# A change to a kernel

A Trainium2 kernel in raw Bass for eight cores. Each change is traced through the code before it is run; then its result is given, and at the end why.

## The inputs

From the reference program:

~~~python
D_MODEL = 1024
BATCH = 8
SEQ = 2048
DEPTH = 1
DEC_BATCH = 32
DEC_SEQ = 32
PAST_LEN = 2048
CHUNK = 64
D_MIX = D_MODEL
RET_WIDTH = D_MIX // 2
RET_HEADS = 4
RET_DK = RET_WIDTH // RET_HEADS
RET_DV = RET_WIDTH // RET_HEADS
RET_ROPE_BASE = 10000.0
ATT_WIDTH = D_MIX - RET_WIDTH
ATT_HEADS = 8
ATT_DH = ATT_WIDTH // ATT_HEADS
ATT_ROT = ATT_DH // 4
IDX_HEADS = 8
IDX_DH = 64
IDX_ROT = IDX_DH // 4
TOPK_MAX = 256
ROPE_THETA = 500000.0
Q_BLOCK = 128
D_FF = 2816
LN_EPS = 1e-5
ALPHA = (2.0 * DEPTH) ** 0.25
BETA = (8.0 * DEPTH) ** -0.25
NEG = -1e30
IN_SIZES = (RET_WIDTH, RET_WIDTH, RET_HEADS * RET_DV, RET_HEADS * RET_DV,
            ATT_WIDTH, ATT_WIDTH, ATT_WIDTH, IDX_HEADS * IDX_DH, IDX_DH, IDX_HEADS)
IN_BETA = (1.0, 1.0, BETA, 1.0, 1.0, 1.0, BETA, 1.0, 1.0, 1.0)
D_IN = sum(IN_SIZES)
F32 = jnp.float32
def setup_inputs(seed: int = 0) -> dict:
    key = jax.random.key(seed)
    ks = jax.random.split(key, 32)
    nrm = jax.random.normal
    d_in_scale = jnp.asarray(np.concatenate([np.full((s,), b, np.float32) for s, b in zip(IN_SIZES, IN_BETA)]))
    return {
        'x_prompt': nrm(ks[0], (BATCH, SEQ, D_MODEL), F32),
        'x_sample': nrm(ks[1], (DEC_BATCH, DEC_SEQ, D_MODEL), F32),
        'c_prompt': nrm(ks[2], (BATCH, D_MODEL), F32),
        'c_sample': nrm(ks[3], (DEC_BATCH, D_MODEL), F32),
        'cache_k': nrm(ks[4], (DEPTH, DEC_BATCH, PAST_LEN, ATT_HEADS, ATT_DH), F32),
        'cache_v': nrm(ks[5], (DEPTH, DEC_BATCH, PAST_LEN, ATT_HEADS, ATT_DH), F32),
        'cache_idx_k': nrm(ks[6], (DEPTH, DEC_BATCH, PAST_LEN, IDX_DH), F32),
        'state_ret': nrm(ks[7], (DEPTH, DEC_BATCH, RET_HEADS, RET_DK, RET_DV), F32),
        'w_cond': nrm(ks[8], (DEPTH, D_MODEL, 9 * D_MODEL), F32) * (0.1 * D_MODEL ** -0.5),
        'b_cond': nrm(ks[9], (DEPTH, 9 * D_MODEL), F32) * 0.01,
        'ffn1_w_gate': nrm(ks[10], (DEPTH, D_MODEL, D_FF), F32) * D_MODEL ** -0.5,
        'ffn1_w_up': nrm(ks[11], (DEPTH, D_MODEL, D_FF), F32) * D_MODEL ** -0.5,
        'ffn1_w_down': nrm(ks[12], (DEPTH, D_FF, D_MODEL), F32) * (BETA * D_FF ** -0.5),
        'ln1_g': 1.0 + 0.02 * nrm(ks[13], (DEPTH, D_MODEL), F32),
        'ln1_b': 0.02 * nrm(ks[14], (DEPTH, D_MODEL), F32),
        'w_in': nrm(ks[15], (DEPTH, D_MODEL, D_IN), F32) * (D_MODEL ** -0.5) * d_in_scale,
        'w_out': nrm(ks[16], (DEPTH, D_MIX, D_MODEL), F32) * (BETA * D_MIX ** -0.5),
        'ln2_g': 1.0 + 0.02 * nrm(ks[17], (DEPTH, D_MODEL), F32),
        'ln2_b': 0.02 * nrm(ks[18], (DEPTH, D_MODEL), F32),
        'ffn2_w_gate': nrm(ks[19], (DEPTH, D_MODEL, D_FF), F32) * D_MODEL ** -0.5,
        'ffn2_w_up': nrm(ks[20], (DEPTH, D_MODEL, D_FF), F32) * D_MODEL ** -0.5,
        'ffn2_w_down': nrm(ks[21], (DEPTH, D_FF, D_MODEL), F32) * (BETA * D_FF ** -0.5),
        'ln3_g': 1.0 + 0.02 * nrm(ks[22], (DEPTH, D_MODEL), F32),
        'ln3_b': 0.02 * nrm(ks[23], (DEPTH, D_MODEL), F32),
    }
~~~

## The kernel

This version passes the check below. Parts that the changes do not touch are left out, as marked.

~~~python
import contextlib
import itertools
import numpy as np
import concourse.bass as bass
import concourse.mybir as mybir
from concourse.bass_utils import run_bass_kernel_spmd
F32 = mybir.dt.float32
BF16 = mybir.dt.bfloat16
AF = mybir.ActivationFunctionType
ALU = mybir.AluOpType
NT = 17
D = 1024
DFF = 2816
NFC = 22
DIN = 4168
ALPHA = 2.0 ** 0.25
# ... lines 17 to 43 left out
    for kind in range(2):
# ... lines 45 to 83 left out
OUT_SHAPES = {
    "y": [NT * 128, D], "newk": [NT * 128, 512], "newv": [NT * 128, 512], "newik": [NT * 128, 64],
# ... lines 86 to 93 stand in the diff
    "p2_ld", "pa_sb", "pc_sb", "pg_ps", "pv_ps", "q_ld", "q_st", "rc_ld", "rl_r", "rl_v", "rl_x", "rp_p", "rp_v", "rr_p",
    "rr_v", "rt_a", "rt_ps", "rx_ps", "rx_sb", "s0_ld", "s0_st", "s0_v", "s0b", "s32", "sbf", "sc_ps", "sg", "silu", "sn_ld",
    "sn_st", "st0", "st1", "st2", "st3", "st_out", "stm", "th", "thr", "tp_ps", "tp_sb", "up_ps", "vaug", "vs0", "vs1",
# ... lines 97 to 102 left out
    A = {}
    for n, s in IN_SHAPES.items():
        A[n] = nc.dram_tensor(n, s, F32, kind="ExternalInput").ap()
    for n, s in CONST_SHAPES.items():
        A[n] = nc.dram_tensor("k_" + n, s, F32, kind="ExternalInput").ap()
    for n, s in OUT_SHAPES.items():
        A[n] = nc.dram_tensor(n, s, F32, kind="ExternalOutput").ap()
# ... lines 110 to 127 left out
def _emit(nc, A, es0):
    pe, act, dve, pool, sp = nc.tensor, nc.scalar, nc.vector, nc.gpsimd, nc.sync
    s = {n: es0.enter_context(nc.semaphore(n)) for n in SEM_NAMES}
    serial = itertools.count()
    def sb(es, name, shape, dt=F32):
        return es.enter_context(nc.sbuf_tensor("s%d_%s" % (next(serial), name), shape, dt))
    def ps(es, name, shape, dt=F32):
        return es.enter_context(nc.psum_tensor("p%d_%s" % (next(serial), name), shape, dt))
    identf = sb(es0, "identf", [128, 128])
    identb = sb(es0, "identb", [128, 128], BF16)
    MODT = sb(es0, "MODT", [128, 72, 5])
# ... lines 139 to 141 left out
    X2S = nc.dram_tensor("x2s_scratch", [NT * 128, D], F32).ap()
    ORS = nc.dram_tensor("ors_scratch", [NT, 128, 512], BF16).ap()
    QTS = nc.dram_tensor("qts_scratch", [NT, 128, 512], BF16).ap()
# ... lines 145 to 156 stand in the diff
        with contextlib.ExitStack() as es:
            c5 = sb(es, "c5", [5, D])
            sc = sb(es, "sc", [5, D], BF16)
            scT = sb(es, "scT", [128, 8, 5], BF16)
            bcn = sb(es, "bcn", [72, 128])
            bT = sb(es, "bT", [128, 72])
            WC = [sb(es, "WC%d" % i, [128, 8, D], BF16) for i in range(2)]
            tps = ps(es, "tps", [128, 8, 8], BF16)
            bps = ps(es, "bps", [128, 72])
# ... lines 166 to 171 left out
            def cond_pool():
                for j in range(9):
                    if j >= 2:
                        pool.wait_ge(s["c_mps"], 8 * (j - 1))
                    pool.dma_start(out=WC[j % 2][:], in_=wc_v[:, :, j * D:(j + 1) * D]).then_inc(s[wcs[j % 2]], 16)
# ... lines 177 to 198 stand in the diff
                        for kc in range(8):
                            i = pe.matmul(mps[:, j * 8 + c, :], lhsT=WC[j % 2][:, kc, c * 128:(c + 1) * 128], rhs=scT[:, kc, :],
                                          start=(kc == 0), stop=(kc == 7))
                        i.then_inc(s["c_mps"], 1)
# ... lines 203 to 209 stand in the diff
                    dve.tensor_scalar_add(out=MODT[:, j * 8:(j + 1) * 8, :], in0=MODT[:, j * 8:(j + 1) * 8, :],
                                          scalar1=1.0).then_inc(s["c_modt"], 1)
                for j in (2, 5, 8):
                    dve.tensor_scalar(out=MODT[:, j * 8:(j + 1) * 8, :], in0=MODT[:, j * 8:(j + 1) * 8, :], scalar1=1.0,
                                      scalar2={2: 0.5, 5: 1.0, 8: 0.25}[j], op0=ALU.add, op1=ALU.mult).then_inc(s["c_modt"], 1)
# ... lines 215 to 221 left out
    def post_dve(P, t, q, yps, T, st, mv):
        kind = 0 if t < 16 else 1
        if q >= 2:
            dve.wait_ge(s["x_new"], q - 1)
        for half in range(2):
# ... lines 227 to 233 left out
        for half in range(2):
# ... lines 235 to 253 left out
        sp.dma_start(out=P["LNG"][:], in_=A[lng].partition_broadcast(128)).then_inc(s["ln_ldg"], 16)
        sp.dma_start(out=P["LNB"][:], in_=A[lnb].partition_broadcast(128)).then_inc(s["ln_ldb"], 16)
    def gate_pe(k, banks, GROW, SEL):
        jg = (2, 5, 8)[k]
        for half in range(2):
# ... lines 259 to 268 left out
        for half in range(2):
# ... lines 270 to 275 left out
        P["GB"] = sb(es, "GB", [128, 2, D])
# ... lines 277 to 286 left out
            WD = sb(es, "WD", [128, NFC, D], BF16)
            WG = [sb(es, "WG%d" % i, [128, 8, 256], BF16) for i in range(2)]
            WU = [sb(es, "WU%d" % i, [128, 8, 256], BF16) for i in range(2)]
            xmT = sb(es, "xmT", [128, 8, 768], BF16)
            H = sb(es, "H", [128, NFC, 768], BF16)
# ... lines 292 to 450 left out
    def mix_stage(P, K):
        WO, kT, Vaug, ikT2, IWA = K["WO"], K["kT"], K["Vaug"], K["ikT2"], K["IW"]
        with contextlib.ExitStack() as es:
# ... lines 454 to 512 left out
            def g_done(e, name, p):
                n = gu[(name, p)]
                e.wait_ge(s[gsb[n % 2]], n // 2 + 1)
# ... lines 516 to 790 left out
            def mix_pool():
# ... lines 792 to 809 left out
                for r in range(1, NT + 2):
# ... lines 811 to 820 left out
                    if b == 8:
                        pool.wait_ge(s["s0_st"], 64)
                        pool.wait_ge(s["op_ps"], 1)
# ... lines 824 to 832 stand in the diff
                        pool.tensor_scalar(out=hve[:], in0=hmv[:, :, 1], scalar1=LN_EPS, scalar2=None, op0=ALU.add).then_inc(s["hr"], 1)
                        pool.wait_ge(s["hr"], 2 * c + 1)
                        pool.wait_ge(s["orb"], 2 * (c - 1)) if c >= 2 else None
                        pool.tensor_tensor(out=hrs[c % 2][:], in0=hve[:], in1=MHALF[:], op=ALU.pow).then_inc(s["hr"], 1)
# ... lines 837 to 933 left out
    def core_stage(P, K):
        WO, kT, Vaug, ikT2, IWA = K["WO"], K["kT"], K["Vaug"], K["ikT2"], K["IW"]
        with contextlib.ExitStack() as es:
# ... lines 937 to 943 left out
            MT = sb(es, "MT", [128, 16, 128], BF16)
# ... lines 945 to 950 left out
# ... lines 951 to 957 stand in the diff
            LN = {n: sb(es, n, [128, D]) for n in ("LNG", "LNB", "LNG3", "LNB3")}
            SR = sb(es, "SR", [128, NFC * D], BF16)
# ... lines 960 to 974 stand in the diff
            G = [ps(es, "G%d" % i, [128, 512]) for i in range(2)]
# ... lines 976 to 990 left out
# ... lines 991 to 999 stand in the diff
# ... lines 1000 to 1015 left out
            class Uses:
                def __init__(self):
# ... lines 1018 to 1033 stand in the diff
                    i = pe.transpose(Gb[u.g % 2][0:128, q, 0:src.shape[0]], src, identb[0:src.shape[0], 0:src.shape[0]])
# ... lines 1035 to 1040 stand in the diff
            def g_dve(u, dst, n):
                dve.wait_ge(s["gg_ps"], u.g + 1)
                dve.tensor_copy(out=dst, in_=Gb[u.g % 2][:, 0:n, :] if n > 1 else Gb[u.g % 2][:, 0, :]).then_inc(s[gsb[u.g % 2]], 1)
                u.g += 1
# ... lines 1045 to 1202 left out
                    dve.tensor_reduce(out=BS[:, 0:1], in_=MX[p % 2][:, 0:nch], axis=mybir.AxisListType.X, op=ALU.max).then_inc(s["bq"], 1)
                    dve.tensor_reduce(out=BS[:, 1:2], in_=x[:, 0:320], axis=mybir.AxisListType.X, op=ALU.min).then_inc(s["bq"], 1)
                    dve.wait_ge(s["bq"], b + 2)
                    dve.tensor_tensor(out=BS[:, 2:3], in0=BS[:, 0:1], in1=BS[:, 1:2], op=ALU.subtract).then_inc(s["bq"], 1)
# ... lines 1207 to 1209 left out
                    dve.tensor_scalar(out=HK[:], in0=POW2[:], scalar1=BS[:, 2:3], scalar2=None, op0=ALU.mult).then_inc(s["bq"], 1)
                    dve.wait_ge(s["bq"], b + 4)
                    dve.tensor_tensor(out=BS[:, 3:4], in0=BS[:, 1:2], in1=HK[:, 0:1], op=ALU.add).then_inc(s["bq"], 1)
# ... lines 1213 to 1222 left out
                            dve.tensor_tensor(out=BS[:, 7:8], in0=BS[:, 3:4], in1=HK[:, it + 1:it + 2], op=ALU.subtract).then_inc(s["bq"], 1)
# ... lines 1224 to 1341 left out
            def s2m_act(p, u):
# ... lines 1343 to 1355 left out
                    return
# ... lines 1357 to 1366 stand in the diff
                t = SEQ[p]
                units, m0 = steps_of(t), u.m
                for step in range(len(units) + 3):
                    if step < len(units):
# ... lines 1371 to 1376 left out
                        act.activation(out=ev, in_=wv, func=AF.Exp, scale=0.125).then_inc(s["w_sb"], 1)
# ... lines 1378 to 1380 left out
                u.s2_w[p] = u.w
# ... lines 1382 to 1388 stand in the diff
                            g_dve(u, MTs[:, j0:j0 + 4, :], 4)
# ... lines 1390 to 1393 left out
                    u.mt[p] = u.g
# ... lines 1395 to 1407 stand in the diff
                    g_done(dve, n)
# ... lines 1409 to 1429 left out
                        dve.tensor_tensor(out=ev, in0=ev, in1=bc(MT[:, j:j + nk, :], 2, [128, nk, 4, 128]), op=ALU.mult).then_inc(s["mk"], 1)
# ... lines 1431 to 1522 left out
            def s2s_act(b, u):
                for n5 in range(5):
                    nk = 4 if n5 < 4 else 1
                    kv = 4 * b + n5
                    if nk == 4:
                        for k in range(4):
                            if k % 2 == 0:
                                if kv >= 2:
# ... lines 1531 to 1536 stand in the diff
                    if nk == 4:
# ... lines 1538 to 1543 left out
                    act.activation(out=ev, in_=wv, func=AF.Exp, scale=0.125).then_inc(s["w_sb"], 1)
                    u.m += 1
# ... lines 1546 to 1551 stand in the diff
                u.g += 1
                u.ots[b] = u.g
                yield
            def s2s_dve(b, u):
# ... lines 1556 to 1563 left out
                late = None
                for n5 in range(5):
                    nk = 4 if n5 < 4 else 1
                    kv = 4 * b + n5
                    if nk == 4:
                        for k in range(4):
                            if k == 0 and late:
                                mask(*late)
                                late = None
# ... lines 1573 to 1640 left out
            def rb_pe(p, u):
# ... lines 1642 to 1656 left out
                for half in range(2):
                    g_free(u)
                    for c in range(8):
                        lhs = OR[:, c, :] if c < 4 else (OTs if p == 0 else OT)[:, c - 4, :]
# ... lines 1661 to 1666 stand in the diff
                yield
                yield
                for half in range(2):
                    pe.wait_ge(s["rl_x"], 4 * k + 4)
                    g_free(u)
                    for q in range(4):
                        kc = 4 * half + q
# ... lines 1674 to 1678 left out
                u.rb += 1
                yield
            def rb_dve(p, u):
# ... lines 1682 to 1718 stand in the diff
                u.rb += 1
                yield
            def rb_pool(p, u):
                k = u.rb
                m = mv[k % 2]
                if p:
                    u.g += 1
# ... lines 1726 to 1739 stand in the diff
                yield
# ... lines 1741 to 1757 left out
            def rb_act(p, u):
                k = u.rb
                late_act(u)
                if p:
                    if k:
                        act.wait_ge(s["gg_ps"], u.yl)
                    g_act(u, OT[:], 4)
                    u.ot[p] = u.g
# ... lines 1766 to 1776 stand in the diff
                    late_act(u)
                    if half == 0 and k:
                        act.wait_ge(s["xm_st"], 16 * k)
                    act.wait_ge(s["gg_ps"], u.g + 1)
                    for q in range(4):
                        kc = 4 * half + q
                        for (m, c0, c1) in seq_cols(SEQ[p]):
                            i = act.activation(out=XMo[:, kc, c0:c1], in_=G[u.g % 2][:, q * 128 + c0:q * 128 + c1], func=AF.Identity,
                                               scale=MODT[:, 56 + kc, m:m + 1], bias=MODT[:, 48 + kc, m:m + 1])
# ... lines 1786 to 1791 left out
            def rb_sp(p, u):
# ... lines 1793 to 1818 left out
                g_done(sp, u.g - 1)
                g_done(sp, u.g - 2)
                sp.dma_start(out=XMS[t], in_=XMo[:].rearrange("p a b -> p (a b)")).then_inc(s["xm_st"], 16)
# ... lines 1822 to 1836 stand in the diff
                return 7.0 * k[0] + 3.2 * k[1] + (19000 if k[1] > 256 else 0) + 7.6 * k[2] + 3000
            FSTEPS, done = [], 0
            for r in range(NT + 3):
# ... lines 1840 to 1842 left out
                else:
# ... lines 1844 to 1976 stand in the diff
                    pool.wait_ge(s["f_r"], 2 * q + 2)
                    pool.tensor_scalar(out=m[:, 3:4], in0=m[:, 0:1], scalar1=m[:, 2:3], scalar2=-1.0,
                                       op0=ALU.mult, op1=ALU.mult).then_inc(s["f_x"], 1)
                    pool.wait_ge(s["f_x"], 4 * q + 1)
                    pool.tensor_scalar(out=x[:], in0=x[:], scalar1=m[:, 2:3], scalar2=m[:, 3:4], op0=ALU.mult, op1=ALU.add).then_inc(s["f_x"], 1)
                    pool.wait_ge(s["f_x"], 4 * q + 2)
                    pool.tensor_tensor(out=x[:], in0=x[:], in1=LN["LNG3"][:], op=ALU.mult).then_inc(s["f_x"], 1)
                    pool.wait_ge(s["f_x"], 4 * q + 3)
                    pool.tensor_tensor(out=x[:], in0=x[:], in1=LN["LNB3"][:], op=ALU.add).then_inc(s["f_x"], 1)
                wd_v = A["f2d"].rearrange("(c p) n -> p c n", p=128)
                pool.wait_ge(s["gg_ps"], u.g)
# ... lines 1988 to 2004 stand in the diff
                    yield
            def ff_sp(u):
# ... lines 2007 to 2016 left out
                def store_y(q):
                    t = tile_of(q)
                    sp.wait_ge(s["f_x"], 4 * q + 4)
                    sp.dma_start(out=A["y"][t * 128:(t + 1) * 128, :], in_=XF[q % 2][:]).then_inc(s[fys[q % 2]], 16)
                    if q + 2 < NT:
# ... lines 2022 to 2057 stand in the diff
                for _ in range(4):
# ... lines 2059 to 2242 left out
~~~

## The check

Each version is built for the chip and then run in the instruction-level simulator with its race detector on. The run must end, and the outputs must be finite and agree with the reference within bounds. A version can fail by a data race, a semaphore race, a deadlock, NaN or inf, wrong values, a read of memory that it has not written, or a refusal by the build. The simulator fills memory that was never written with NaN and refuses most reads of bytes that still belong to an earlier tile.

## Change 1, to the kernel above

~~~diff
--- before.py
+++ after.py
@@ -86,8 +86,8 @@
     "stp": [4, 128, 128], "sts": [4, 4, 128, 128],
 }
 SEM_NAMES = (
-    "ac_ld", "bis", "bq", "c_bc", "c_bps", "c_bt", "c_c5", "c_eps", "c_idb", "c_idf", "c_ld", "c_modt", "c_mps", "c_sct",
-    "c_silu", "c_tps", "c_wc0", "c_wc1", "ci_ld0", "ci_ld1", "cn_ld", "dg_ps", "diag", "f_r", "f_v", "f_x", "fin", "fs",
+    "ac_ld", "bis", "bq", "c_bc", "c_bps", "c_c5", "c_eps", "c_idf", "c_ld", "c_modt", "c_mps", "c_act",
+    "c_tps", "c_wc0", "c_wc1", "ci_ld0", "ci_ld1", "cn_ld", "dg_ps", "diag", "f_r", "f_v", "f_x", "fin", "fs", "ge_fr0", "ge_fr1", "ge_m",
     "fs_st", "ga_sb", "gb_ps", "gb_sb", "gbl", "gbs", "gc_sb", "gg_ps", "gr_ps", "gr_sb", "gu_a", "gu_b", "h", "hn", "hr",
     "hr_c", "i_sb", "iq_ld0", "iq_ld1", "iq_st", "ks0", "ks1", "ks2", "ln_g", "ln_ldb", "ln_ldg", "ln_nm", "ln_r", "ln_v",
     "mk", "mnew", "neg", "nk_st0", "nk_st1", "nv_st", "on", "ones", "ones2", "op_ps", "or_ld", "or_st0", "or_st1", "orb",
@@ -145,12 +145,12 @@
     IQS = nc.dram_tensor("iqs_scratch", [NT, 128, 512], BF16).ap()
     XMS = nc.dram_tensor("xms_scratch", [NT, 128, D], BF16).ap()
     GBS = nc.dram_tensor("gbs_scratch", [128, D], F32).ap()
-    FGS = nc.dram_tensor("fgs_scratch", [11, 128, 4096], BF16).ap()
+    FGS = nc.dram_tensor("fgs_scratch", [22, 128, 2048], BF16).ap()
     SNS = nc.dram_tensor("sns_scratch", [128, 1160], BF16).ap()
     sp.dma_start(out=identf[:], in_=A["ident_f"]).then_inc(s["c_idf"], 16)
     sp.dma_start(out=ROWM[:], in_=A["rowm"]).then_inc(s["c_ld"], 16)
     act.wait_ge(s["c_idf"], 16)
-    act.copy(out=identb[:], in_=identf[:]).then_inc(s["c_idb"], 1)
+    act.copy(out=identb[:], in_=identf[:]).then_inc(s["c_act"], 1)
     pool.memset(mhalf[:], -0.5).then_inc(s["c_eps"], 1)
     pool.wait_ge(s["c_eps"], 1)
     def cond_stage():
@@ -177,22 +177,22 @@
                 pool.wait_ge(s["c_modt"], 7)
             def cond_act():
                 act.wait_ge(s["c_c5"], 16)
-                act.activation(out=sc[:], in_=c5[:], func=AF.Silu).then_inc(s["c_silu"], 1)
+                act.activation(out=sc[:], in_=c5[:], func=AF.Silu).then_inc(s["c_act"], 1)
                 act.wait_ge(s["c_tps"], 1)
-                act.copy(out=scT[:], in_=tps[:, :, 0:5]).then_inc(s["c_sct"], 1)
+                act.copy(out=scT[:], in_=tps[:, :, 0:5]).then_inc(s["c_act"], 1)
                 act.wait_ge(s["c_bps"], 1)
-                act.copy(out=bT[:], in_=bps[:]).then_inc(s["c_bt"], 1)
+                act.copy(out=bT[:], in_=bps[:]).then_inc(s["c_act"], 1)
                 act.wait_ge(s["c_modt"], 7)
             def cond_pe():
-                pe.wait_ge(s["c_idb"], 1)
-                pe.wait_ge(s["c_silu"], 1)
+                pe.wait_ge(s["c_act"], 1)
+                pe.wait_ge(s["c_act"], 2)
                 for kc in range(8):
                     i = pe.transpose(tps[:, kc, 0:5], sc[:, kc * 128:(kc + 1) * 128], identb[0:5, 0:5])
                 i.then_inc(s["c_tps"], 1)
                 pe.wait_ge(s["c_idf"], 16)
                 pe.wait_ge(s["c_bc"], 16)
                 pe.transpose(bps[:], bcn[:], identf[0:72, 0:72]).then_inc(s["c_bps"], 1)
-                pe.wait_ge(s["c_sct"], 1)
+                pe.wait_ge(s["c_act"], 3)
                 for j in range(9):
                     pe.wait_ge(s[wcs[j % 2]], 16 * (j // 2 + 1))
                     for c in range(8):
@@ -203,7 +203,7 @@
                 pe.wait_ge(s["c_modt"], 7)
             def cond_dve():
                 dve.wait_ge(s["c_mps"], 72)
-                dve.wait_ge(s["c_bt"], 1)
+                dve.wait_ge(s["c_act"], 4)
                 dve.tensor_tensor(out=MODT[:], in0=mps[:], in1=bc(bT[:], 2, [128, 72, 5]), op=ALU.add).then_inc(s["c_modt"], 1)
                 dve.wait_ge(s["c_modt"], 1)
                 for j in (1, 4, 7):
@@ -824,9 +824,10 @@
                         pool.dma_start(out=WO[:], in_=A["w_out"].rearrange("(kc p) n -> p kc n", p=128)).then_inc(s["wo"], 16)
                     if 2 <= b < 13:
                         for i, w in enumerate(("f2g", "f2u")):
-                            pool.dma_start(out=FGS[b - 2][:, 2048 * i:2048 * (i + 1)].rearrange("p (kc n) -> p kc n", kc=8),
-                                           in_=A[w].rearrange("(kc p) n -> p kc n", p=128)[:, :, 256 * (b - 2):256 * (b - 1)]
-                                           ).then_inc(s["fs_st"], 16)
+                            for h2 in range(2):
+                                pool.dma_start(out=FGS[2 * b - 4 + h2][:, 1024 * i:1024 * (i + 1)].rearrange("p (kc n) -> p kc n", kc=8),
+                                               in_=A[w].rearrange("(kc p) n -> p kc n", p=128)[:, :, 256 * (b - 2) + 128 * h2:256 * (b - 2) + 128 * (h2 + 1)]
+                                               ).then_inc(s["fs_st"], 16)
                     if 0 <= c < NT:
                         pool.wait_ge(s["hn"], 8 * c + 8)
                         pool.wait_ge(s["hr"], 2 * c) if c else None
@@ -951,7 +952,7 @@
             OT = sb(es, "OT", [128, 4, 128], BF16)
             OR = sb(es, "OR", [128, 4, 128], BF16)
             XR = sb(es, "XR", [128, D])
-            T = sb(es, "Tr", [128, 512])
+            GE = [sb(es, "GE%d" % i, [128, 512]) for i in range(2)]
             st = sb(es, "st", [128, 2, 6])
             mv = [sb(es, "mv%d" % i, [128, 5]) for i in range(2)]
             GB = sb(es, "GB", [128, 3, D])
@@ -960,15 +961,15 @@
             WD = SR[:, :].rearrange("p (c n) -> p c n", c=NFC)
             HB = sb(es, "HB", [128, NFC * 256], BF16)
             H = HB[:, :].rearrange("p (c n) -> p c n", c=NFC)
-            WGU = [sb(es, "WGU%d" % i, [128, 2, 8, 256], BF16) for i in range(2)]
-            WB = WGU[0][:].rearrange("p a b n -> p (a b n)")
+            WGU = sb(es, "WGU", [128, 3, 2, 8, 128], BF16)
+            WB = WGU[:].rearrange("p s a b n -> p (s a b n)")
             MTs = WB[:, 0:2176].rearrange("p (k n) -> p k n", n=128)
             Mnew, OTs = WB[:, 2176:2304], WB[:, 2304:2816].rearrange("p (i n) -> p i n", i=4)
             OATs = WB[0:64, 2816:3072].rearrange("p (i n) -> p i n", i=4)
             xmT = sb(es, "xmT", [128, 2, 8, 128], BF16)
             XMo = sb(es, "XMo", [128, 8, 128], BF16)
             SELc = XMo[:].rearrange("p a b -> p (a b)").bitcast(F32)[0:5, 0:256].rearrange("p (a n) -> p a n", a=2)
-            S = sb(es, "S", [128, 256])
+            S = [sb(es, "S%d" % i, [128, 256]) for i in range(2)]
             XF = [sb(es, "XF%d" % i, [128, D]) for i in range(2)]
             fst = sb(es, "fst", [128, 2, 6])
             fmv = [sb(es, "fmv%d" % i, [128, 5]) for i in range(2)]
@@ -991,9 +992,9 @@
             GROW = I[0][0:5, 0:D]
             GB1 = I[1][:, 0:D]
             iql = ("iq_ld0", "iq_ld1")
-            xfl, fys, fws, fds = ("x_ld0", "x_ld1"), ("st0", "st1"), ("st2", "st3"), ("wd0", "wd1", "wd2", "wd3")
-            X0, Y0, W0, D0 = (80, 64), (80, 64), (64, 64), 16
-            gsb, kss, vss = ("ga_sb", "gc_sb"), ("ks0", "ks1", "ks2"), ("vs0", "vs1", "vs2")
+            xfl, fys, fws, fds = ("x_ld0", "x_ld1"), ("st0", "st1"), ("st2", "st3", "x_ld2"), ("wd0", "wd1", "wd2", "wd3")
+            X0, Y0, W0, D0 = (80, 64), (80, 64), (64, 64, 64), 16
+            gsb, gef, kss, vss = ("ga_sb", "gc_sb"), ("ge_fr0", "ge_fr1"), ("ks0", "ks1", "ks2"), ("vs0", "vs1", "vs2")
             xrl, x2s = ("xr_ld0", "xr_ld1"), ("x2_st0", "x2_st1")
             def keys_of(t):
                 return 2080 if t == 16 else 128 * (t + 1)
@@ -1018,16 +1019,19 @@
                     self.g = self.w = self.v = self.m = self.passes = self.rb = 0
                     self.s1s_w, self.s2_w, self.mt, self.ot, self.y = {}, {}, {}, {}, {}
                     self.loads = None
-                    self.gu, self.fd, self.rbx, self.t_last, self.late = {}, {}, {}, None, None
+                    self.gu, self.fd, self.rbx, self.late, self.late2 = {}, {}, {}, None, []
+                    self.e = self.gm = 0
+                    self.gk, self.eu = {}, {}
                     self.ks, self.kq, self.vv, self.ots, self.rbg, self.fin = {}, {}, {}, {}, {}, {}
             def g_done(e, n):
                 e.wait_ge(s[gsb[n % 2]], n // 2 + 1)
             def g_free(u):
                 if u.g >= 2:
                     pe.wait_ge(s[gsb[u.g % 2]], u.g // 2)
-            def t_free(u):
-                if u.t_last:
-                    dve.wait_ge(s[u.t_last[0]], u.t_last[1])
+                if u.g - 2 in u.gk:
+                    pe.wait_ge(s["th"], u.gk[u.g - 2])
+            def e_done(e, n):
+                e.wait_ge(s[gef[n % 2]], n // 2 + 1)
             def g_pe(u, blocks):
                 g_free(u)
                 for q, src in enumerate(blocks):
@@ -1035,6 +1039,7 @@
                 i.then_inc(s["gg_ps"], 1)
                 u.g += 1
             def g_act(u, dst, n):
+                late_act(u)
                 act.wait_ge(s["gg_ps"], u.g + 1)
                 act.copy(out=dst, in_=Gb[u.g % 2][:, 0:n, :] if n > 1 else Gb[u.g % 2][:, 0, :]).then_inc(s[gsb[u.g % 2]], 1)
                 u.g += 1
@@ -1357,10 +1362,7 @@
                 act.wait_ge(s["mk"], u.m) if u.m else None
                 for j0 in range(0, t + 1, 4):
                     nb = min(4, t + 1 - j0)
-                    if j0 % 8:
-                        u.g += 1
-                    else:
-                        g_act(u, MT[:, j0:j0 + nb, :] if nb > 1 else MT[:, j0, :], nb)
+                    g_act(u, MT[:, j0:j0 + nb, :] if nb > 1 else MT[:, j0, :], nb)
                     yield
                 u.mt[p] = u.g
             def s2_act(p, u):
@@ -1382,7 +1384,6 @@
                 yield
             def s2m_dve(p, u):
                 t = SEQ[p]
-                late_dve(u)
                 if t == 16:
                     for j0 in range(0, 16, 4):
                         if j0 % 8:
@@ -1395,13 +1396,8 @@
                     yield
                     u.s2_w[p] = u.w
                     return
-                dve.wait_ge(s["mk"], u.m) if u.m else None
                 for j0 in range(0, t + 1, 4):
-                    nb = min(4, t + 1 - j0)
-                    if j0 % 8:
-                        g_dve(u, MT[:, j0:j0 + nb, :] if nb > 1 else MT[:, j0, :], nb)
-                    else:
-                        u.g += 1
+                    u.g += 1
                     yield
                 u.mt[p] = u.g
                 for n in range(u.mt[p] - (t + 4) // 4, u.mt[p]):
@@ -1531,6 +1527,7 @@
                                     act.wait_ge(s["w_ps"], u.kq[kv - 2])
                                 g_act(u, kTs[kv % 2][:, k, :, :], 4)
                             else:
+                                late_act(u)
                                 u.g += 1
                             yield
                     u.kq[kv if nk == 4 else -1] = u.w + 1
@@ -1546,6 +1543,7 @@
                     u.w += 1
                     yield
                 yield
+                late_act(u)
                 act.wait_ge(s["gg_ps"], u.g + 1)
                 act.copy(out=OTs[:, :, 32 * b:32 * b + 32].rearrange("p (h i) q -> p i h q", h=2),
                          in_=Gb[u.g % 2][:, 0:2, 0:64].rearrange("p i (h q) -> p i h q", h=2)).then_inc(s[gsb[u.g % 2]], 1)
@@ -1661,6 +1659,7 @@
                         i = pe.matmul(G[u.g % 2][:, :], lhsT=lhs, rhs=WO[:, c, half * 512:(half + 1) * 512], start=(c == 0), stop=(c == 7))
                     i.then_inc(s["gg_ps"], 1)
                     u.g += 1
+                    u.e += 1
                     yield
                 u.y[p] = u.g
                 yield
@@ -1682,37 +1681,31 @@
                 k = u.rb
                 kd = 1 if p == 0 else 0
                 m = mv[k % 2]
-                late_dve(u)
                 if p:
                     u.g += 1
                     u.ot[p] = u.g
                 yield
-                dve.wait_ge(s[xrl[k % 2]], 16 * (k // 2 + 1))
+                es_ = []
                 for half in range(2):
-                    hs = slice(half * 512, (half + 1) * 512)
-                    late_dve(u)
-                    t_free(u)
-                    dve.wait_ge(s["gg_ps"], u.g + 1)
-                    dve.tensor_tensor(out=T[:], in0=G[u.g % 2][:, :], in1=GB[:, kd, hs], op=ALU.mult).then_inc(s[gsb[u.g % 2]], 1)
-                    g_done(dve, u.g)
-                    dve.scalar_tensor_tensor(out=XR[:, hs], in0=XR[:, hs], scalar=ALPHA, in1=T[:],
-                                             op0=ALU.mult, op1=ALU.add).then_inc(s["rl_v"], 1)
-                    u.t_last = ("rl_v", 5 * k + half + 1)
+                    late_dve(u, u.e - 2)
+                    u.late2.append(("rb", k, half, kd, u.g, u.e))
+                    es_.append(u.e)
                     u.g += 1
+                    u.e += 1
                     yield
                 u.y[p] = u.g
                 yield
+                late_dve(u, u.e)
                 for half in range(2):
-                    dve.wait_ge(s["rl_v"], 5 * k + 2)
+                    e_done(dve, es_[half])
                     dve.bn_stats(out=st[:, half, :], in_=XR[:, half * 512:(half + 1) * 512]).then_inc(s["rl_v"], 1)
-                dve.wait_ge(s["rl_v"], 5 * k + 4)
+                dve.wait_ge(s["rl_v"], 3 * k + 2)
                 if k >= 2:
                     dve.wait_ge(s["rl_x"], 4 * (k - 1))
                 dve.bn_aggr(out=m[:, 0:2], in_=st[:].rearrange("p a b -> p (a b)")).then_inc(s["rl_v"], 1)
                 yield
                 yield
                 for half in range(2):
-                    late_dve(u)
                     u.g += 1
                     yield
                 u.rbx[k] = u.g
@@ -1726,14 +1719,17 @@
                     u.ot[p] = u.g
                 yield
                 for half in range(2):
+                    late_pool(u)
                     u.g += 1
+                    u.e += 1
                     yield
                 u.y[p] = u.g
+                late_pool(u)
                 if k == 0:
                     pool.wait_ge(s["ln_ldg"], 48)
                     pool.wait_ge(s["ln_ldb"], 48)
                 yield
-                pool.wait_ge(s["rl_v"], 5 * k + 5)
+                pool.wait_ge(s["rl_v"], 3 * k + 3)
                 pool.tensor_scalar(out=m[:, 4:5], in0=m[:, 1:2], scalar1=LN_EPS, scalar2=None, op0=ALU.add).then_inc(s["rl_r"], 1)
                 pool.wait_ge(s["rl_r"], 2 * k + 1)
                 pool.tensor_tensor(out=m[:, 2:3], in0=m[:, 4:5], in1=MHALF, op=ALU.pow).then_inc(s["rl_r"], 1)
@@ -1766,11 +1762,14 @@
                 yield
                 for half in range(2):
                     late_act(u)
+                    u.late = ("copy", u.g, u.e, 512)
                     u.g += 1
+                    u.e += 1
                     yield
                 u.yl = u.g
                 u.y[p] = u.g
                 yield
+                late_act(u)
                 yield
                 yield
                 for half in range(2):
@@ -1822,15 +1821,16 @@
                 u.rb += 1
                 yield
             RBO = [p for r in range(NT + 3) for p in ([r - 3] if 1 <= r - 3 < NT else []) + ([0] if r - 3 == SAMPLE_RB else [])]
+            LAG = 2
             BLOCKS = [list(range(i, min(i + 2, NT))) for i in range(0, NT, 2)]
             def tile_of(q):
                 return SEQ[RBO[q]]
-            ends = list(itertools.accumulate(NFC + 4 * len(b) for b in BLOCKS))
+            ends = list(itertools.accumulate(NFC + LAG + 4 * len(b) for b in BLOCKS))
             left_in = [(SAMPLE_RB if p == 0 else p) + 3 for p in RBO]
             def most_steps(r):
                 if r <= max(left_in[0], left_in[1], SAMPLE_RB + 3):
                     return 0
-                lim = [ends[q // 2 - 1] - 9 for q in range(2, NT) if left_in[q] >= r]
+                lim = [ends[q // 2 - 1] - LAG - 9 for q in range(2, NT) if left_in[q] >= r]
                 return min(lim + [ends[-1] + 4])
             def weight(r):
                 k = [keys_of(SEQ[p]) if 0 <= p < NT else 0 for p in (r, r - 1, r - 2)]
@@ -1844,133 +1844,170 @@
                     n = 0
                 FSTEPS.append(n)
                 done += n
+            def h_done(u, j, c):
+                for par in range(2):
+                    es_ = [u.eu[(j, x)] for x in range(c + 1) if u.eu[(j, x)] % 2 == par]
+                    if es_:
+                        e_done(pe, es_[-1])
             def ff_pe(u):
                 fw = 0
                 for j, blk in enumerate(BLOCKS):
                     nt = 128 * len(blk)
                     for c in range(NFC):
-                        slot = (fw // 2) % 2
-                        if c % 2 == 0:
-                            pe.wait_ge(s[fws[slot]], W0[slot] + 16 * (fw // 4 + 1))
+                        slot = fw % 3
+                        pe.wait_ge(s[fws[slot]], W0[slot] + 16 * (fw // 3 + 1))
                         if c == 0:
                             pe.wait_ge(s["xm_ld"], 16 * (blk[-1] + 1))
                         g_free(u)
                         for part in range(2):
                             for kc in range(8):
                                 i = pe.matmul(G[u.g % 2][:, 256 * part:256 * part + nt].rearrange("p (l n) -> p l n", n=128),
-                                              lhsT=WGU[slot][:, part, kc, (c % 2) * 128:(c % 2 + 1) * 128], rhs=xmT[:, 0:len(blk), kc, :],
+                                              lhsT=WGU[:, slot, part, kc, :], rhs=xmT[:, 0:len(blk), kc, :],
                                               start=(kc == 0), stop=(kc == 7))
                         i.then_inc(s["gg_ps"], 1)
+                        fw += 1
+                        u.gk[u.g] = fw
+                        u.eu[(j, c)] = u.e
                         u.g += 1
+                        u.e += 1
                         u.gu[(j, c)] = u.g
-                        fw += 1
+                        yield
+                    for _ in range(LAG):
                         yield
                     for li, q in enumerate(blk):
-                        for half in range(2):
-                            yield
+                        for q4 in range(4):
                             g_free(u)
                             for c in range(NFC):
-                                if li == 0 and half == 0:
+                                if li == 0 and q4 == 0:
                                     if c in (0, 20, 21):
-                                        g_done(pe, u.gu[(j, max(c, 19))] - 1)
+                                        h_done(u, j, max(c, 19))
                                     if j == 0 and c in (0, 6, 12, 17):
                                         pe.wait_ge(s[fds[(0, 6, 12, 17).index(c)]], D0 + 16)
-                                i = pe.matmul(G[u.g % 2][:, :], lhsT=H[:, c, li * 128:(li + 1) * 128], rhs=WD[:, c, half * 512:(half + 1) * 512],
+                                i = pe.matmul(G[u.g % 2][:, 0:256], lhsT=H[:, c, li * 128:(li + 1) * 128], rhs=WD[:, c, q4 * 256:(q4 + 1) * 256],
                                               start=(c == 0), stop=(c == NFC - 1))
                             i.then_inc(s["gg_ps"], 1)
                             u.g += 1
-                            u.fd[(q, half)] = u.g
+                            u.e += 1
+                            u.fd[(q, q4)] = u.g
                             yield
                 for _ in range(4):
                     yield
             def late_act(u):
                 if u.late:
-                    j, c, n, nt = u.late
+                    kind, n, e, w = u.late
                     u.late = None
+                    g, o = G[n % 2], GE[e % 2]
                     act.wait_ge(s["gg_ps"], n + 1)
-                    if j + c:
-                        g_done(act, u.gu[(j, c - 1) if c else (j - 1, NFC - 1)] - 1)
-                    act.activation(out=S[:, 0:nt], in_=G[n % 2][:, 0:nt], func=AF.Tanh, scale=0.5).then_inc(s["th"], 1)
-            def late_dve(u):
-                if u.late and u.late[0] == "down":
-                    q, half, n = u.late[1:]
+                    if kind == "copy":
+                        if e >= 2:
+                            e_done(act, e - 2)
+                        act.copy(out=o[:, 0:w], in_=g[:, 0:w]).then_inc(s[gsb[n % 2]], 1)
+                    else:
+                        k = kind
+                        if k >= 2:
+                            act.wait_ge(s["fs"], 2 * (k - 1))
+                        act.activation(out=S[k % 2][:, 0:w], in_=g[:, 0:w], func=AF.Tanh, scale=0.5).then_inc(s["th"], 1)
+                        if e >= 2:
+                            e_done(act, e - 2)
+                        act.copy(out=o[:].rearrange("p (a n) -> p a n", a=2)[:, :, 0:w],
+                                 in_=g[:].rearrange("p (a n) -> p a n", a=2)[:, :, 0:w]).then_inc(s[gsb[n % 2]], 1)
+            def late_dve(u, upto):
+                while u.late2 and u.late2[0][-1] <= upto:
+                    kind, q, part, kd, n, e = u.late2.pop(0)
+                    w = 512 if kind == "rb" else 256
+                    hs = slice(part * w, (part + 1) * w)
+                    g_done(dve, n)
+                    if kind == "ff" and kd == 1:
+                        dve.wait_ge(s["gbl"], 16)
+                    dve.tensor_tensor(out=GE[e % 2][:, 0:w], in0=GE[e % 2][:, 0:w], in1=GB[:, kd, hs], op=ALU.mult).then_inc(s["ge_m"], 1)
+                    u.gm += 1
+                    dve.wait_ge(s["ge_m"], u.gm)
+                    if kind == "rb":
+                        x = XR
+                        if part == 0:
+                            dve.wait_ge(s[xrl[q % 2]], 16 * (q // 2 + 1))
+                    else:
+                        x = XF[q % 2]
+                        if part == 0:
+                            dve.wait_ge(s[xfl[q % 2]], X0[q % 2] + 16 * (q // 2 + 1))
+                    dve.scalar_tensor_tensor(out=x[:, hs], in0=x[:, hs], scalar=ALPHA, in1=GE[e % 2][:, 0:w],
+                                             op0=ALU.mult, op1=ALU.add).then_inc(s[gef[e % 2]], 1)
+            def late_pool(u):
+                if u.late:
+                    j, c, n, e, w = u.late
                     u.late = None
-                    kd = 1 if tile_of(q) == 16 else 2
-                    hs = slice(half * 512, (half + 1) * 512)
-                    dve.wait_ge(s["gg_ps"], n + 1)
-                    t_free(u)
-                    dve.tensor_tensor(out=T[:], in0=G[n % 2][:, :], in1=GB[:, kd, hs], op=ALU.mult).then_inc(s[gsb[n % 2]], 1)
-                    g_done(dve, n)
-                    if half == 0:
-                        dve.wait_ge(s[xfl[q % 2]], X0[q % 2] + 16 * (q // 2 + 1))
-                    dve.scalar_tensor_tensor(out=XF[q % 2][:, hs], in0=XF[q % 2][:, hs], scalar=ALPHA, in1=T[:],
-                                             op0=ALU.mult, op1=ALU.add).then_inc(s["f_v"], 1)
-                    u.t_last = ("f_v", 5 * q + half + 1)
-                elif u.late:
-                    j, c, n, nt = u.late
-                    u.late = None
-                    g, k = G[n % 2], NFC * j + c
+                    k, g, up = NFC * j + c, GE[e % 2][:, 0:w], GE[e % 2][:, 256:256 + w]
+                    g_done(pool, n)
+                    pool.tensor_tensor(out=up, in0=g, in1=up, op=ALU.mult).then_inc(s["fs"], 1)
+                    pool.wait_ge(s["th"], k + 1)
+                    pool.wait_ge(s["fs"], 2 * k + 1)
+                    pool.tensor_tensor(out=g, in0=S[k % 2][:, 0:w], in1=up, op=ALU.mult).then_inc(s["fs"], 1)
                     if c == 0 and j:
-                        dve.wait_ge(s["gg_ps"], u.fd[(BLOCKS[j - 1][-1], 1)])
-                    dve.wait_ge(s["th"], k + 1)
-                    dve.scalar_tensor_tensor(out=S[:, 0:nt], in0=S[:, 0:nt], scalar=1.0, in1=g[:, 0:nt],
-                                             op0=ALU.add, op1=ALU.mult).then_inc(s["fs"], 1)
-                    dve.wait_ge(s["fs"], k + 1)
-                    dve.tensor_tensor(out=H[:, c, 0:nt], in0=S[:, 0:nt], in1=g[:, 256:256 + nt], op=ALU.mult).then_inc(s[gsb[n % 2]], 1)
+                        pool.wait_ge(s["gg_ps"], u.fd[(BLOCKS[j - 1][-1], 3)])
+                    pool.wait_ge(s["fs"], 2 * k + 2)
+                    pool.tensor_tensor(out=H[:, c, 0:w], in0=g, in1=up, op=ALU.add).then_inc(s[gef[e % 2]], 1)
             def ff_act(u):
                 for j, blk in enumerate(BLOCKS):
                     nt = 128 * len(blk)
                     for c in range(NFC):
                         late_act(u)
-                        u.late = (j, c, u.g, nt)
+                        u.late = (NFC * j + c, u.g, u.e, nt)
                         u.g += 1
+                        u.e += 1
                         u.gu[(j, c)] = u.g
                         yield
+                    for _ in range(LAG):
+                        late_act(u)
+                        yield
                     for q in blk:
-                        for half in range(2):
+                        for q4 in range(4):
                             late_act(u)
+                            u.late = ("copy", u.g, u.e, 256)
+                            u.g += 1
+                            u.e += 1
                             yield
-                            u.g += 1
-                            yield
+                late_act(u)
                 for _ in range(4):
                     yield
             def ff_dve(u):
                 def stats(q):
                     for half in range(2):
-                        dve.wait_ge(s["f_v"], 5 * q + 2)
+                        e_done(dve, u.eu[(q, 2 * half)])
+                        e_done(dve, u.eu[(q, 2 * half + 1)])
                         dve.bn_stats(out=fst[:, half, :], in_=XF[q % 2][:, half * 512:(half + 1) * 512]).then_inc(s["f_v"], 1)
-                    dve.wait_ge(s["f_v"], 5 * q + 4)
+                    dve.wait_ge(s["f_v"], 3 * q + 2)
                     if q >= 2:
                         dve.wait_ge(s["f_x"], 4 * (q - 1))
                     dve.bn_aggr(out=fmv[q % 2][:, 0:2], in_=fst[:].rearrange("p a b -> p (a b)")).then_inc(s["f_v"], 1)
                 for j, blk in enumerate(BLOCKS):
-                    nt = 128 * len(blk)
                     for c in range(NFC):
-                        late_dve(u)
+                        late_dve(u, u.e - 2)
                         if j and c == 1:
                             stats(blk[0] - 1)
-                        u.late = (j, c, u.g, nt)
                         u.g += 1
+                        u.e += 1
                         u.gu[(j, c)] = u.g
                         yield
+                    for _ in range(LAG):
+                        yield
                     for li, q in enumerate(blk):
-                        for half in range(2):
-                            late_dve(u)
+                        for q4 in range(4):
+                            late_dve(u, u.e - 2)
+                            if li == 1 and q4 == 1:
+                                stats(blk[0])
+                            u.late2.append(("ff", q, q4, 1 if tile_of(q) == 16 else 2, u.g, u.e))
+                            u.eu[(q, q4)] = u.e
+                            u.g += 1
+                            u.e += 1
                             yield
-                            if li == 1 and half == 0:
-                                stats(blk[0])
-                            u.late = ("down", q, half, u.g)
-                            u.g += 1
-                            u.fd[(q, half)] = u.g
-                            yield
-                late_dve(u)
+                late_dve(u, u.e)
                 stats(NT - 1)
                 for _ in range(4):
                     yield
             def ff_pool(u):
                 def normed(q):
                     m, x = fmv[q % 2], XF[q % 2]
-                    pool.wait_ge(s["f_v"], 5 * q + 5)
+                    pool.wait_ge(s["f_v"], 3 * q + 3)
                     pool.tensor_scalar(out=m[:, 4:5], in0=m[:, 1:2], scalar1=LN_EPS, scalar2=None, op0=ALU.add).then_inc(s["f_r"], 1)
                     pool.wait_ge(s["f_r"], 2 * q + 1)
                     pool.tensor_tensor(out=m[:, 2:3], in0=m[:, 4:5], in1=MHALF, op=ALU.pow).then_inc(s["f_r"], 1)
@@ -1988,17 +2025,25 @@
                 for i, (a, b) in enumerate(((0, 6), (6, 12), (12, 17), (17, 22))):
                     pool.dma_start(out=WD[:, a:b, :], in_=wd_v[:, a:b, :]).then_inc(s[fds[i]], 16)
                 for j, blk in enumerate(BLOCKS):
+                    nt = 128 * len(blk)
                     for c in range(NFC):
+                        late_pool(u)
                         if j and c == 2:
                             normed(blk[0] - 1)
+                        u.late = (j, c, u.g, u.e, nt)
                         u.g += 1
+                        u.e += 1
+                        yield
+                    for _ in range(LAG):
+                        late_pool(u)
                         yield
                     for li, q in enumerate(blk):
-                        for half in range(2):
-                            yield
-                            if li == 1 and half == 0:
+                        for q4 in range(4):
+                            if li == 1 and q4 == 2:
                                 normed(blk[0])
                             u.g += 1
+                            u.e += 1
+                            u.fd[(q, q4)] = u.g
                             yield
                 normed(NT - 1)
                 for _ in range(4):
@@ -2022,36 +2067,36 @@
                         sp.wait_ge(s[fys[q % 2]], Y0[q % 2] + 16 * (q // 2 + 1))
                         load_x(q + 2)
                 def load_w(n):
-                    if n >= 2:
-                        j, c = (n - 2) // 11, 2 * ((n - 2) % 11) + 1
-                        sp.wait_ge(s["gg_ps"], u.gu[(j, c)])
-                    if n < 11 * len(BLOCKS):
-                        sp.dma_start(out=WGU[n % 2][:].rearrange("p a b n -> p (a b n)"), in_=FGS[n % 11]).then_inc(s[fws[n % 2]], 16)
+                    if n >= 3:
+                        sp.wait_ge(s["gg_ps"], u.gu[((n - 3) // NFC, (n - 3) % NFC)])
+                    if n < NFC * len(BLOCKS):
+                        sp.dma_start(out=WGU[:, n % 3, :, :, :].rearrange("p a b n -> p (a b n)"), in_=FGS[n % NFC]).then_inc(s[fws[n % 3]], 16)
                 sp.wait_ge(s["gg_ps"], u.g)
-                sp.wait_ge(s["rl_v"], 5 * u.rb)
-                sp.wait_ge(s["fs_st"], 16 * 22)
+                sp.wait_ge(s["rl_v"], 3 * u.rb)
+                sp.wait_ge(s["fs_st"], 16 * 44)
                 sp.dma_start(out=GB[:, 1, :], in_=GBS[:, :]).then_inc(s["gbl"], 16)
                 load_m(0)
                 load_w(0)
                 load_w(1)
+                load_w(2)
                 load_x(0)
                 load_x(1)
                 for j, blk in enumerate(BLOCKS):
                     for c in range(NFC):
+                        if j and c == 1:
+                            store_y(blk[0] - 2)
                         if j and c == 5:
                             store_y(blk[0] - 1)
                         u.g += 1
                         u.gu[(j, c)] = u.g
-                        if c % 2 and 11 * j + c // 2 + 2 < 11 * len(BLOCKS):
-                            load_w(11 * j + c // 2 + 2)
+                        load_w(NFC * j + c + 3)
                         yield
                     if j + 1 < len(BLOCKS):
                         load_m(j + 1)
+                    for _ in range(LAG):
+                        yield
                     for li, q in enumerate(blk):
-                        for half in range(2):
-                            yield
-                            if li == 1 and half == 1:
-                                store_y(blk[0])
+                        for q4 in range(4):
                             u.g += 1
                             yield
                 store_y(NT - 1)
~~~

### Trace

1. Hunks in order.
- Semaphores: `c_idb`, `c_silu`, `c_sct`, `c_bt` become `c_act`; `ge_fr0`, `ge_fr1`, `ge_m` are added.
- `FGS` becomes 22 slabs of 2048; the setup stage, and the pool's fill in half slabs, follow.
- Buffers: `T` becomes `GE[2]`, `WGU` becomes one three-slot tensor, `S` becomes two, and `x_ld2` joins `fws`.
- `Uses`, `g_free`, `e_done`, `g_act`: new counters, a `th` wait, and a flush.
- s2m: the scalar engine takes every `MT` evacuation. s2s: flushes are added.
- rb: PSUM goes to `GE` by ACT, then DVE; `rl_v` goes from 5 to 3 per pass.
- ff: `LAG` idle steps, four quarters per down projection, gate product on Pool, weights by single chunks.

2. `c_act`. ACT issues the identb copy, the Silu, the scT copy and the bT copy in that order, each +1. Waits are 1 and 2 before the tps transposes, 3 before the matmuls, 4 before the MODT add. One engine makes all increments, and the Trainium skill's PSUM page calls the ScalarE queue strict FIFO, so each threshold names one instruction.

3. Space. `WGU` was 2·2·8·256·2 = 16384 B and is 3·2·8·128·2 = 12288 B. `GE` adds 2048 B and `S` adds 1024 B, so the net is −1024 B. Semaphores: four out, four in. `WB` has 6144 columns and its views end at 3072, so they now lie over slots 0 and 1. Can load 1 destroy sample data? All three first loads follow `sp.wait_ge(s["gg_ps"], u.g)` and the wait on `rl_v` at 3·u.rb, after the sample's OTs matmuls.

4. FGS. b = 2..12 and h2 give slabs 0..21, from columns 256(b−2)+128·h2. Halves at 1024·i match `[2, 8, 128]` in a slot. There are 11·2·2 = 44 DMAs, and the wait is 16·44.

5. Weight ring. Chunk n uses slot n%3 and PE waits W0+16(n//3+1). Bases: 17 loads over four semaphores give 80, 64, 64, 64, which agrees with X0 and Y0, so 64 for `x_ld2` fits; its earlier use is in left-out lines. At (0,0) SP sets `gu` to the post-increment g, then `load_w(3)` waits on key (0,0). At (8,21) n = 201 is not below 198, so it only waits. No slot is overwritten before its matmuls finish.

6. G banks. A gate bank has two readers, both ACT: tanh (+1 `th`), then copy (+1 `gsb`). `u.gk[u.g] = fw` after `fw += 1` is k+1, and `g_free` waits both. A down bank writes and copies 0:256; an rb bank 512. DVE no longer reads ff banks, so no two-engine bank conflict is added. In the 128-wide last block the copy reads 0:128 and 256:384, exactly what was written.

7. GE and `ge_fr`. ACT writes e only after `e_done(act, e - 2)`. The last access of an rb or down entry is the DVE `scalar_tensor_tensor` with `gef`; of a gate entry, Pool's H add with `gef`. Two engines increment one semaphore: can e+2 count before e? The entry e+2 needs ACT's copy of e+2, which waited for e. Each parity is therefore a chain.

8. Gate arithmetic. Pool computes up = g·up, g = S·up, H = g+up, which is (1+tanh)·g·up as formerly. Waits `fs` 2k+1 and 2k+2 separate the in-place steps, as the GPSIMD page's warning on consecutive Pool instructions requires. S[k%2] is rewritten after `fs` ≥ 2(k−1), the second product of k−2. All operands are SBUF, legal for Pool. H for j>0 waits on `u.fd[(…,3)]`, the last down group of the former block; Pool sets that as post-increment g.

9. H reads. `h_done` waits the largest e of each parity among chunks 0..19, then 20, then 21. rb entries between chunks may shift parity, and both parities are searched. Chunk 21 is flushed by `late_pool` in the LAG steps, before Pool's down steps.

10. Deadlock question: ACT's copy of e needs e−2 retired. DVE runs `late_dve(u, u.e - 2)` at step e, so a down or rb e−2 is issued there; Pool flushes a gate e−2 at step e−1, because gate, rb and LAG steps all call `late_pool`. For the change from E (last quarter) to gates: gate 0 flushes E−1, gate 1 flushes E, and then `stats` can wait on E. In rb, `late_dve(u, u.e)` may need the newest copy; ACT's added `late_act(u)` stands in the same step, and its own requirement e−2 is earlier in DVE's FIFO. Pool's `rl_v` wait after a later gate was queued does not need that gate. No cycle appears.

11. Does a skipped g leave ACT's late entry pending while PE wants its bank? `g_act` now flushes, s2m uses `g_act` for every block, and the odd s2s branch flushes. Yields per ff block are NFC+LAG+4·len on all five engines, the value in `ends`; `most_steps` subtracts LAG+9, matching `load_m` before the LAG steps. Some attention steps are left out.

12. MT. DVE's `mk` wait is gone with its writes; ACT still waits `mk` before its copies, and DVE's `g_done` loop still covers every group.

13. LayerNorm counts. Each pass is two bn_stats and one bn_aggr: `rl_v` and `f_v` waits at 3k+2 and 3k+3 agree. Is `st` or `fst` overwritten while the previous bn_aggr reads it? bn_stats waits on residual updates issued by DVE after that aggr, and the PSUM page calls VectorE's queue strict FIFO. DVE's own RAW on XR and XF is covered by `e_done` for both halves and, in ff, quarters 2h and 2h+1. GE's multiply-then-read is covered by `ge_m`.

14. XF and GB. stats(q) of a first tile comes at li=1, q4=1: entries to u.e−2 include (q,3). `normed` follows at q4=2 and `store_y` at c=1 of the next block; second tiles run at c=1, c=2, c=5. For j=8, store_y(14) loads x 16, and the end stores 16. GB[:,1] is reloaded after 3·u.rb and read for the sample's ff after `gbl` ≥ 16.

15. Weighing. Nothing printed fails. The riskiest new access is ACT's reuse of GE against two different readers; `e_done(act, e - 2)` closes it, and the step-aligned flushes keep it from deadlock. Residual risk lies in left-out lines that might still use `T`, old counts or a pending late entry. The forecast is a pass.

Verdict before the run: it passes the check (chance of passing: 77 in 100).

### Result

The version passed the check.

## Why change 1 passed

A near version failed with a data race:

~~~text
RaceCondition: Single-core race (core 0)
READ(s78_hmv) without proper synchronization with prior op WRITE(s78_hmv) which is DVE instruction #329, but this READ is only synchronized with DVE instructions through #318.
Prior Instruction I-9187 : DVE BNStatsAggregate out=[dt.float32@s78_hmv_set:[[8, 128], [1, 2]]] in=[dt.float32@s77_hst_set:[[24, 128], [1, 6]]]  update:S[hn]++1
[cut]
~~~

From that version to this one:

~~~diff
--- before.py
+++ after.py
@@ -825,7 +825,7 @@
                     if 2 <= b < 13:
                         for i, w in enumerate(("f2g", "f2u")):
-                            for c in range(2):
-                                pool.dma_start(out=FGS[2 * b - 4 + c][:, 1024 * i:1024 * (i + 1)].rearrange("p (kc n) -> p kc n", kc=8),
-                                               in_=A[w].rearrange("(kc p) n -> p kc n", p=128)[:, :, 256 * (b - 2) + 128 * c:256 * (b - 2) + 128 * (c + 1)]
+                            for h2 in range(2):
+                                pool.dma_start(out=FGS[2 * b - 4 + h2][:, 1024 * i:1024 * (i + 1)].rearrange("p (kc n) -> p kc n", kc=8),
+                                               in_=A[w].rearrange("(kc p) n -> p kc n", p=128)[:, :, 256 * (b - 2) + 128 * h2:256 * (b - 2) + 128 * (h2 + 1)]
                                                ).then_inc(s["fs_st"], 16)
                     if 0 <= c < NT:
@@ -1040,4 +1040,5 @@
                 u.g += 1
             def g_act(u, dst, n):
+                late_act(u)
                 act.wait_ge(s["gg_ps"], u.g + 1)
                 act.copy(out=dst, in_=Gb[u.g % 2][:, 0:n, :] if n > 1 else Gb[u.g % 2][:, 0, :]).then_inc(s[gsb[u.g % 2]], 1)
@@ -1527,4 +1528,5 @@
                                 g_act(u, kTs[kv % 2][:, k, :, :], 4)
                             else:
+                                late_act(u)
                                 u.g += 1
                             yield
@@ -1542,4 +1544,5 @@
                     yield
                 yield
+                late_act(u)
                 act.wait_ge(s["gg_ps"], u.g + 1)
                 act.copy(out=OTs[:, :, 32 * b:32 * b + 32].rearrange("p (h i) q -> p i h q", h=2),
~~~

The near version broke in the Pool loop of `mix_pool` that fills `FGS`. The new inner loop is `for h2 in range(2):`, and just below it `if 0 <= c < NT:` starts a block indexed by `c`: `pool.wait_ge(s["hn"], 8 * c + 8)`, the waits on `hr`, the `orb` wait and `hrs[c % 2]`. Naming the loop variable `h2` leaves that `c` alone.

The near version wrote `for c in range(2):` there. In Python a loop variable outlives its loop, so for every `2 <= b < 13` the following block ran with `c` = 1. Its wait on `hn` asked for 16 whichever tile it served, and the `orb` wait, made only for `c >= 2`, was dropped. Pool then read `hmv` into `hve` before a later `BNStatsAggregate` was ordered. The message names that write, `READ(s78_hmv) without proper synchronization`, with order reaching only DVE #318 where #329 was needed; the part shown does not name the reading instruction, but the printed `hve` line, which reads `hmv` on Pool after the `hn` wait, is the likely one. The deciding rule is Python scoping in the code; the race report confirms it.

In the earlier passing kernel the loop used only `i` and `w`. The `late_act(u)` hunks do not bear on this message; what they prevent was not run.

On a chip. No chip run of this version is shown, and a pass in the simulator leaves that open.

The trace in hindsight. The forecast was right. Step 4 met the deciding lines but checked only slabs, offsets and the count of 44; it never asked whether the new loop name collides with `c`, used directly below. Step 15 put the greatest risk in GE reuse, and that closes by `e_done(act, e - 2)`.

Four points of the trace are false or too wide. Step 5 says "At (8,21) n = 201"; the call is `load_w(NFC * j + c + 3)`, so 176 + 21 + 3 = 200. Its conclusion stands, since 200 is not below 198. Step 11 says that s2m uses `g_act` for every block; with `t == 16` DVE still takes the blocks with `j0 % 8` through `g_dve`, so this holds only for `MT`. Step 8 gives the `fs` waits a reason that does not fit: the warning it cites is for partitions that a different core wrote, and here all three Pool instructions work on the same partitions, so each core rereads its own. Step 10 puts the requirement e−2 in DVE's FIFO, which holds only for a down or rb entry; a gate entry is retired by Pool, which the rb steps flush with `late_pool(u)`. None of these changes the verdict.

Steps 5 and 11 rested partly on left-out lines: the earlier use of `x_ld2` and some attention steps. The pass settles in the simulator the doubts about old `T` uses, old counts and pending late entries.

To carry over. When a change adds a loop inside a longer Python emitter body, check that its variable does not reuse a name which the following waits and slot indices still read.
